# A change to a kernel

A Trainium2 kernel in raw Bass. Each change is traced through the code before it is run; then its result is given, and at the end why.

## The inputs

From the reference program:

~~~python
D_MODEL = 2048
BATCH = 1
SEQ = 256
DEPTH = 1
CHUNK = 64
PLE_DIM = 256
EPS = 1e-6
ATT_HEAD_DIM = 64
ATT_WIDTH = D_MODEL // 2
ATT_HEADS = ATT_WIDTH // ATT_HEAD_DIM
BAND_CHUNKS = 9
MAX_REL_DIST = 256
GLA_HEADS = 4
GLA_WIDTH = D_MODEL // 2
GLA_DV = GLA_WIDTH // GLA_HEADS
GLA_KEY_WIDTH = GLA_WIDTH // 2
GLA_DK = GLA_KEY_WIDTH // GLA_HEADS
GLA_GATE_RANK = 16
GLA_GATE_TAU = 16.0
MIX_WIDTH = ATT_WIDTH + GLA_WIDTH
IN_SPLITS = (ATT_WIDTH, ATT_WIDTH, ATT_WIDTH,
             GLA_KEY_WIDTH, GLA_KEY_WIDTH,
             GLA_WIDTH, GLA_WIDTH,
             GLA_GATE_RANK)
IN_PROJ_WIDTH = sum(IN_SPLITS)
D_FF = 5632
CONV_WIDTH = 3
HEAD_DIM = 64
A_Q_HEADS = 16
A_KV_HEADS = 4
A_GROUP = A_Q_HEADS // A_KV_HEADS
WINDOW = 128
B_HEADS = 16
BLOCK = 128
D_FF_2 = ((8 * D_MODEL // 3 + 255) // 256) * 256
A_Q_W = A_Q_HEADS * HEAD_DIM
A_KV_W = A_KV_HEADS * HEAD_DIM
B_W = B_HEADS * HEAD_DIM
IN_WIDTH = sum(IN_SPLITS_2)
_drawn_inputs = setup_inputs
def setup_inputs(seed=0):
    out = dict(first_inputs(seed))
    for name, value in second_inputs(seed + 1).items():
        if name != "x":
            out[name + "_2"] = value
    return out
def setup_inputs(seed=0):
    import zlib
    import numpy as np
    out = dict(_drawn_inputs(seed))
    spreads = {}
    factors = {'b_ffn_conv': 3.537,
     'norm_ple_w': 6.219,
     'norm_mix_g_2': 5.25,
     'sink_logits_2': 34.841,
     'norm_ffn_g_2': 4.071,
     'norm_final_g_2': 7.633}
    for name, (base, spread) in spreads.items():
        noise = np.random.default_rng([zlib.crc32(name.encode()), seed]).standard_normal(out[name].shape)
        drawn = base * np.exp(spread * noise) if base else spread * noise
        out[name] = __import__('jax').numpy.asarray(drawn.astype(out[name].dtype))
    for name, factor in factors.items():
        out[name] = (out[name] * factor).astype(out[name].dtype)
    return out
~~~

## The kernel

This version passes the check below. Parts that the changes do not touch are left out, as marked.

~~~python
from collections import namedtuple
from contextlib import ExitStack
import concourse.bass as bass
from concourse import mybir
F32 = mybir.dt.float32
F32R = mybir.dt.float32r
ACT = mybir.ActivationFunctionType
ALU = mybir.AluOpType
AXX = mybir.AxisListType.X
P = 128
T = 256
TB = T // P
D = 2048
KT = D // P
# ... lines 15 to 19 left out
HEADS = 16
PAIRS = HEADS // 2
# ... lines 22 to 25 left out
GLA_DV = 256
# ... lines 27 to 38 left out
FKT = FF // P
# ... lines 40 to 46 left out
C_OUT1 = C_IN1 + GATE1 // NT * 8
C_UP1 = C_OUT1 + D // NT * 8
C_DOWN1 = C_UP1 + 2 * FF // NT * 8
C_PROJ = C_DOWN1
C_PLE = C_PROJ + D // NT
C_IN2 = C_PLE + D // NT * 8
C_BR = C_IN2 + 8704 // NT * 8
C_OUT2 = C_BR + D // NT * 8
C_UP2 = C_OUT2 + D // NT * 8
# ... lines 56 to 68 left out
G_Y1 = G_X1 + 8
G_F1 = G_Y1 + 4
G_P = G_F1 + 8
G_PLE = G_P + 1
G_X2 = G_PLE + 8
G_M2 = G_X2 + 8
G_F2 = G_M2 + 8
X_PLE, X_NORM = 0, 4
N_IN1, N_F1, N_PLE, N_END1, N_IN2, N_F2, N_END2 = range(7)
# ... lines 78 to 95 left out
def landed(n):
    return sum(2 if m < C_OUT1 and (m - C_IN1) // 8 in QK_TILES else 1 for m in range(n % RING, n + 1, RING))
# ... lines 98 to 103 left out
Quad = namedtuple("Quad", "n half step j seven entry loads reused slots emptied rounded summed split opens ends")
def quads(stages, slots, between):
    made, loads = [], [0] * ENTRIES
    multiplied, rounded, summed, split = DOWN1[:4]
    for first_half, orders, at_end in stages:
        if made:
            multiplied, rounded, summed, split = [n + more for n, more in zip((multiplied, rounded, summed, split), between)]
        filled, at, behind = [0] * slots, FIRST_SLOT, [0] * ENTRIES
        for half, order in enumerate(orders):
            sevens = [i for i, (_, seven) in enumerate(order) if seven]
            for i, (j, seven) in enumerate(order):
# ... lines 115 to 131 left out
                made.append(Quad(len(made), first_half + half, i, j, seven, e, loads[e], behind[e], places, emptied,
                                 rounded, summed, split, i == group[0], i == group[-1]))
                behind[e] = split + 1
# ... lines 135 to 141 left out
    sevens, eights = iter(sevens), iter(eights)
# ... lines 143 to 180 left out
OUT_SEVENS, PLE_SEVENS = 3, 2
OUT_MERGES, PLE_MERGES = 8, 8
OUT1 = Counts(0, 0, 0, 0, 0, 0)
DOWN1 = behind_counts(OUT1, OUT_SEVENS, OUT_MERGES)
ACT_STEPS = 10
SLOTS, FIRST_SLOT, ENTRIES = 15, 4, 3
# ... lines 187 to 191 left out
UP_BETWEEN = [sum(n) for n in zip(out_counts(PLE_SEVENS), out_counts(OUT_SEVENS), UP_COUNTS)]
QUADS = quads(((0, ORDERS[0], True), (2, ORDERS[1], False)), SLOTS, UP_BETWEEN)
QUADS1, QUADS2 = QUADS[:2 * PER_HALF], QUADS[2 * PER_HALF:]
LAST = QUADS1[-1]
PLE = Counts(multiplied_by(LAST.n), LAST.rounded + 1, LAST.summed, LAST.split + 1, DOWN1.copied + 2, DOWN1.merged + 16)
OUT2 = behind_counts(PLE, PLE_SEVENS, PLE_MERGES)
UP_USED, UP_ROUNDED, UP_SUMMED, UP_SPLIT, UP_COPIED, UP_MERGED = behind_counts(OUT2, OUT_SEVENS, OUT_MERGES)
# ... lines 199 to 208 left out
def two_blocks_kernel(nc, x, p, norm_mix_w, w_in, rel_bias, w_gate_up, b_gate, gla_norm_w, w_out, norm_ffn_w,
# ... lines 210 to 212 left out
    with ctx:
# ... lines 214 to 236 left out
        A = sb("A", [P, KT, 2, T], F32R)
        AH, AL = A[:, :, 0, :], A[:, :, 1, :]
# ... lines 239 to 249 left out
        base = place[0] + (-place[0]) % 512
# ... lines 251 to 285 left out
        gnw = sb("gnw", [P, GLA_DV // P], at=o2 + 32000)
        QT1 = sb("QT1", [P, PAIRS, T], at=o1)
        KT1 = sb("KT1", [P, PAIRS, T], at=o2)
# ... lines 289 to 295 left out
        ZH = sb("ZH", [P, KT, T], F32R, at=o1)
        ZL = sb("ZL", [P, KT, T], F32R, at=o2)
# ... lines 298 to 310 left out
        SR = sb("SR", [P, 2, 7 * P], at=tail)
# ... lines 312 to 328 left out
        ASH = sb("ASH", [P, 2, 4 * P], F32R, at=base + (FKT + 32) * T * 4)
        ASL = sb("ASL", [P, 2, 4 * P], F32R, at=base + 32 * T * 4)
        ASF = sb("ASF", [P, 2, 4 * P], at=base + 32 * T * 4)
# ... lines 332 to 343 left out
        buffers1 = out_buffers("out1", OUT_SEVENS, base + 8192, (base + 28672, o2 + 16384), base + 16384, o2 + 24576, base)
        buffers_ple = out_buffers("ple", PLE_SEVENS, base + 28672, (free2, free2 + 8192), free2 + 16384, free2 + 22528,
                                  free2 + 28672)
        ple_gate = sb("ple_gate", [P, TB, NT], at=o3 + 4096)
        buffers2 = out_buffers("out2", OUT_SEVENS, free2, (base + (FKT + 36) * T * 4, free2 + TB * 2 * D * 4), tail,
# ... lines 349 to 362 left out
        QT2 = sb("QT2", [P, PAIRS, T], at=stationary + 16384)
# ... lines 364 to 375 left out
        QK3 = sb("QK3", [P, PAIRS, 2, T], at=stationary + 16384)
# ... lines 377 to 388 left out
        MH = sb("MH", [P, KT, T], F32R, at=base)
        ML = sb("ML", [P, KT, T], F32R, at=base + 16384)
# ... lines 391 to 398 left out
        turned, turned_hi, turned_lo = sem("turned"), sem("turned_hi"), sem("turned_lo")
# ... lines 400 to 430 left out
        o_full, o_hi, o_lo = sem("o_full"), sem("o_hi"), sem("o_lo")
# ... lines 432 to 450 left out
        q_hi, q_sum, q_lo, q_used = sem("q_hi"), sem("q_sum"), sem("q_lo"), sem("q_used")
# ... lines 452 to 457 left out
        def gain(w, kt):
            return gnw[:, kt % 2:kt % 2 + 1] if w is gnw else nw[:, w, kt:kt + 1]
# ... lines 460 to 499 left out
        def _(sp):
# ... lines 501 to 552 left out
            out_weights(w_out, C_OUT1, OUT1, OUT_SEVENS)
# ... lines 554 to 578 left out
            for q in QUADS1:
# ... lines 580 to 585 left out
                if q.half == 1 and q.step == 12:
# ... lines 587 to 595 left out
            out_weights(w_ple_gate, C_PLE, PLE, PLE_SEVENS)
# ... lines 597 to 600 left out
            out_weights(w_out2, C_OUT2, OUT2, OUT_SEVENS)
# ... lines 602 to 712 left out
        def _(pe):
            def chunk(H, L, kt, base, j, a, first, last, it=None, per=0, into=acc):
# ... lines 715 to 717 left out
                for k in range(CHUNK_KT):
                    if n < 2:
                        pe.wait_ge(*((first_lo, n + 1), (lo_done, n + 1))[k])
                    if n == 0:
                        pe.wait_ge(*((first_xlo, 1), (turned_lo, 1))[k])
                    for tb in range(TB):
# ... lines 724 to 726 left out
                        pe.matmul(o, H[:, kt + k, cols], WH[:, s, k], start=begin, stop=False)
                        pe.matmul(o, H[:, kt + k, cols], WL[:, s, k], start=False, stop=False)
                        mm = pe.matmul(o, L[:, kt + k, cols], WH[:, s, k], start=False, stop=end)
                mm.then_inc(chunk_used, 1)
            def tile(H, L, nk, base, j0, a, count, it=None, per=0, each=1, kt0=0, between=None, groups=None, into=acc):
                if into is acc:
                    pe.wait_ge(acc_free[a], count if it is None else count + each * it)
                for q in range(nk // CHUNK_KT):
                    if groups is not None and base + j0 + q:
                        pe.wait_ge(turned_lo, groups + kt0 // 2 + q + 1)
                    chunk(H, L, kt0 + CHUNK_KT * q, base, j0 + q, a, q == 0, q == nk // CHUNK_KT - 1, it, per, into)
                    if between is not None:
                        between(q)
            def turn(src, group, gs, ready=None, every=False):
                for g in gs:
# ... lines 742 to 746 left out
                    if n >= 4:
                        pe.wait_ge(turned_lo, n - 3)
# ... lines 749 to 760 left out
            def turned_tile(src, group, H, L, nk, base, a, count, ready=None, ahead=False, also=None):
# ... lines 762 to 770 left out
                tile(H, L, nk, base, 0, a, count, groups=group, between=rest)
            def out_seven(H, L, n, j, k, sevens, closes, o, buffers, free):
                cols, first, last = [slice(tb * P, (tb + 1) * P) for tb in range(TB)], k == 0, k == sevens - 1
                wh, wl, sh, sl = four(WH, n), four(WL, n), buffers.high, buffers.low[k % 2]
# ... lines 775 to 778 left out
                def raw(into, kt, tb, h, l, begin, end):
                    return product(into, H[:, kt, cols[tb]], L[:, kt, cols[tb]], h, l, begin, end)
                def summed(into, m, h, l, begin, end):
                    at = slice(m * P, (m + 1) * P)
                    return product(into, buffers.ah[:, j, at], buffers.al[:, j, at], h, l, begin, end)
# ... lines 784 to 797 left out
            def out_tiles(src, group, H, L, base, count, ready, o, sevens, buffers, banks_read, after):
                order, places = out_order(sevens), out_places(sevens)
                last = [max(i for i, (r, j) in enumerate(order) if r == role and j >= sevens) for role in range(2)]
                turned_tile(src, group, H, L, KT, base, 0, pair(count, 0), ready, True)
                pe.wait_ge(acc_free[1], pair(count, 1))
                for i, (role, j) in enumerate(order):
                    if i in places:
                        out_seven(H, L, base + 8 + i, j, places.index(i), sevens, i == places[-1] and i > last[0], o, buffers,
                                  pair(count, 0) + 1)
                    elif i - 1 not in places:
                        chunk(H, L, 2 * j, base + 8, i, 1 - role, i == 0,
                              (i == last[role] and (role or i > places[-1]), i == last[role]))
                def behind(q):
                    if q == 0:
                        pe.wait_ge(merged, o.merged + banks_read)
                    after(q)
                tile(H, L, KT, base, 24, 1, pair(count, 1) + 1, between=behind)
# ... lines 815 to 870 left out
            tile(AH, AL, KT, C_IN1, 0, 0, A_IN1, groups=G_X1, between=turn_next)
# ... lines 872 to 968 left out
            def band_slot(s):
# ... lines 970 to 973 left out
                if p is not None:
                    if p >= 2:
                        pe.wait_ge(o_lo, p - 1)
# ... lines 977 to 998 left out
            for n in range(1, GATE1 // NT):
                tile(AH, AL, KT, C_IN1 + 8 * n, 0, n % 2, A_IN1 + n // 2,
                     between=lambda q: in1_slot(8 * n + q))
            pe.wait_ge(o_lo, PAIRS)
            out_tiles(y1_cols, G_Y1 - 4, ZH, ZL, C_OUT1, A_OUT1, lambda n: (yg_done, n - 1), OUT1, OUT_SEVENS,
                      buffers1, 8, turn_ahead(x_cols, G_F1, slices_of(A_OUT1), 2, 6))
# ... lines 1005 to 1034 left out
            def last_groups(q):
                if q == 1:
                    turn(x_cols, G_F1, [6, 7], slices_of(A_OUT1))
                if q < 3:
                    pe.wait_ge(turned_lo, G_F1 + 2 * q + 4)
# ... lines 1040 to 1045 left out
            pe.wait_ge(turned_lo, G_F1 + 2)
# ... lines 1047 to 1092 left out
            def free_banks(q):
                if q.half % 2 and q.step == 0:
# ... lines 1095 to 1122 left out
            def projected(n):
# ... lines 1124 to 1128 left out
                pe.wait_ge(turned_lo, G_P + 1)
# ... lines 1130 to 1137 left out
            for n in range(D // NT):
                turn(x_cols, G_PLE, [n], whole_slices(0))
                projected(n)
            out_tiles(x_cols, G_PLE, AH, AL, C_PLE, A_PLE, whole_slices(0), PLE, PLE_SEVENS, buffers_ple, 5,
# ... lines 1142 to 1145 left out
            def turn_window(q):
                if q >= 4:
                    pe.wait_ge((qk_copied, qk_copied_v)[q % 2], PAIRS // 2 + (q - 4) // 2 + 1)
                if q < 4:
                    turn_four(PAIRS + q, lambda b, tb: PQ[:, tb, QA2 + (2 * q + b) * P:QA2 + (2 * q + b + 1) * P], q)
                else:
                    pe.wait_ge(kd_done, 7)
                    turn_four(PAIRS + q,
# ... lines 1154 to 1156 left out
            def window_slot(s):
# ... lines 1158 to 1160 left out
                if p is not None:
                    turn_weights(p, PAIRS + p, PB2, 1)
                p = pair_at(WINDOW_SLOTS, s)
                if p is not None:
                    if p == 0:
                        pe.wait_ge(qk_copied, PAIRS // 2 + 3)
                        pe.wait_ge(qk_copied_v, PAIRS // 2 + 3)
                    if p >= 2:
                        pe.wait_ge(o_lo, PAIRS + p - 1)
                    scores(p, PAIRS + p, QT2, KT2, lambda h: h // GROUP)
# ... lines 1171 to 1175 left out
                if q >= 0:
                    if q in (0, 2):
                        pe.wait_ge(o_lo, 2 * PAIRS - 1 + q // 2)
                    if q >= 4:
                        pe.wait_ge((qk_copied, qk_copied_v)[q % 2], PAIRS // 2 + 3 + (q - 4) // 2 + 1)
                    turn_four(PAIRS + 6 + q,
# ... lines 1182 to 1202 left out
            def stick_slot(s):
# ... lines 1204 to 1207 left out
                if p is not None:
                    pe.wait_ge((qk_copied, qk_copied_v)[p % 2], PAIRS // 2 + 3 + p // 2 + 1)
                    if p >= 2:
                        pe.wait_ge(o_lo, 2 * PAIRS + p - 1)
                    elif p == 0:
                        pe.wait_ge(qk_copied, PAIRS // 2 + 7)
                        pe.wait_ge(qk_copied_v, PAIRS // 2 + 7)
# ... lines 1215 to 1226 left out
            pe.wait_ge(o_lo, 3 * PAIRS)
            tile(AH, AL, KT // 2, C_BR, 0, 0, A_BR[0], into=tp)
            tile(AH, AL, KT // 2, C_BR, 4, 1, A_BR[1], kt0=KT // 2)
            with pe.Fori(1, D // NT - 1) as i:
                tile(AH, AL, KT // 2, C_BR, 0, 0, A_BR[0], i, 8)
                tile(AH, AL, KT // 2, C_BR, 4, 1, A_BR[1], i, 8, kt0=KT // 2)
# ... lines 1233 to 1237 left out
            tile(AH, AL, KT // 2, C_BR + 8 * n, 0, 0, A_BR[0] + n)
            tile(AH, AL, KT // 2, C_BR + 8 * n, 4, 1, A_BR[1] + n, kt0=KT // 2,
                 between=turn_ahead(m_cols, G_M2, slices_merged, 0))
            out_tiles(m_cols, G_M2, MH, ML, C_OUT2, A_OUT2, slices_merged, OUT2, OUT_SEVENS, buffers2, 8,
                      turn_ahead(x_cols, G_F2, slices_of(A_OUT2), 2))
# ... lines 1243 to 1256 left out
            turned_tile(x_cols, G_F2, AH, AL, KT, C_UP2, 0, A_UP2[0], slices_of(A_OUT2), ahead=True)
            tile(AH, AL, KT, C_UP2, 8, 1, A_UP2[1])
            def gate_up_seven(it, i, j, k, opens, ends, closes):
# ... lines 1260 to 1265 left out
                def raw(o, kt, tb, h, l, begin, end):
                    return product(o, AH[:, kt, cols[tb]], AL[:, kt, cols[tb]], h, l, begin, end)
# ... lines 1268 to 1285 left out
            def with_sevens(it):
# ... lines 1287 to 1289 left out
                for i, (a, j) in enumerate(order):
# ... lines 1291 to 1294 left out
                    elif i - 1 not in places:
                        chunk(AH, AL, 2 * j, C_UP2 + 16 * it, i, a, i == 0,
                              (i == last[a] and (a or i > places[-1]), i == last[a]))
                    turn_last(i)
            for it in range(1, FF // NT):
                if UP_SEVENS[it]:
                    with_sevens(it)
                else:
                    tile(AH, AL, KT, C_UP2 + 16 * it, 0, 0, A_UP2[0] + it, between=turn_h(it - 1, it == 1))
                    tile(AH, AL, KT, C_UP2 + 16 * it, 8, 1, A_UP2[1] + it)
# ... lines 1305 to 1307 left out
            for q in QUADS2[:-2]:
                free_banks(q)
                if q.half == 2 and q.step == 2:
# ... lines 1311 to 1314 left out
                else:
                    eight(q, turn_h(FF // NT - 1, False) if q.half == 2 and q.step == 0 else None)
# ... lines 1317 to 1326 left out
        def _(act):
# ... lines 1328 to 1338 left out
            def turn(H, group, gs, w=None):
                for g in gs:
                    n = group + g
                    act.wait_ge(turned, n + 1)
                    if w is None:
                        last = act.activation(H[:, 2 * g:2 * g + 2, :].rearrange("p a t -> p (a t)"), tp[:, n % 4, :],
                                              ACT.Copy)
                    else:
                        for k in range(2):
                            last = act.activation(H[:, 2 * g + k, :], tp[:, n % 4, k * T:(k + 1) * T], ACT.Copy,
                                                  scale=gain(w, 2 * g + k))
                    last.then_inc(turned_hi, 1)
            def squares(ready, norm, slices=range(4), junk=junk):
                for n in slices:
                    act.wait_ge(*ready(n))
                    if norm == 0 and n == 0:
                        act.wait_ge(sums_clear, 1)
                    if norm and n == 0:
                        act.wait_ge(sums, norm)
                    for tb in range(TB):
                        k = 8 * norm + 2 * n + tb
# ... lines 1360 to 1363 left out
            def sqrt_of(norm):
                act.wait_ge(mean, norm + 1)
                act.activation(sroot[:], smean[:], ACT.Sqrt).then_inc(root, 1)
            def hi_and_turn(base, j0, H, group, gs, w=None):
                for g in gs:
                    hi(base, [j0 + g - gs[0]])
                    turn(H, group, [g], w)
            def start(base, H, group, w, ready, norm, done=0):
                for n in range(4):
                    hi_and_turn(base, 4 + n, H, group, [4 + n], w)
                    if n >= done:
                        squares(ready, norm, [n])
                if done:
                    hi(base, [8])
                sqrt_of(norm)
# ... lines 1379 to 1383 left out
            def out_sums(base, k, o, buffers, between=None):
# ... lines 1385 to 1389 left out
                for m in range(2):
                    act.wait_ge(q_sum, o.summed + OUT_SUMS + 3 * k + 1 + 2 * m)
                    act.activation(buffers.high[:, 2 * m:2 * m + 2], buffers.sums[k % 2][:, 2 * m:2 * m + 2],
                                   ACT.Copy).then_inc(q_hi, 1)
            def out_chunks(base, o, sevens, buffers, behind_first=None, behind_pair=None):
                hi(base, [8])
                act.wait_ge(q_sum, o.summed + OUT_SUMS)
                act.activation(buffers.ah[:], buffers.af[:], ACT.Copy).then_inc(q_hi, 1)
                hi(base, [9])
                out_sums(base, 0, o, buffers, behind_first)
                hi(base, range(12, 14))
                out_sums(base, 1, o, buffers)
# ... lines 1402 to 1406 left out
                else:
                    out_sums(base, 2, o, buffers)
                    hi(base, range(20, 24))
                act.wait_ge(q_used, o.used + sevens)
                act.activation(buffers.p1[:, 0, :], tp[:, 0, :], ACT.Copy).then_inc(p1_copied, 1)
# ... lines 1412 to 1459 left out
            def out_hi(H, kt, p, g):
                act.wait_ge(o_full, g + 1)
                act.activation(H[:, kt, :], tp[:, banks(p)[0], 0:T], ACT.Copy).then_inc(o_hi, 1)
# ... lines 1463 to 1541 left out
            def band_slot(s):
# ... lines 1543 to 1549 left out
                if p is not None:
                    out_hi(ZH, p, p, p)
# ... lines 1552 to 1565 left out
            hi_and_turn(C_OUT1, 4, ZH, G_Y1 - 4, range(4, 8), gnw)
            out_chunks(C_OUT1, OUT1, OUT_SEVENS, buffers1, behind_pair=lambda: squares(slices_of(A_OUT1), N_F1, [0]))
            hi(C_OUT1, range(24, 28))
            squares(slices_of(A_OUT1), N_F1, [1])
            hi(C_OUT1, range(28, 30))
            hi_and_turn(C_OUT1, 30, AH, G_F1, range(5), 1)
            squares(slices_of(A_OUT1), N_F1, [2])
            hi_and_turn(C_OUT1, 35, AH, G_F1, [5], 1)
            hi(C_UP1, [4])
            turn(AH, G_F1, [6, 7], 1)
# ... lines 1576 to 1658 left out
            for q in QUADS1[3:]:
                roundings(q)
                if q.step == PER_HALF - 2:
                    copy_p1(q.half)
                if q.half == 1 and q.step in (13, 15):
                    n = (q.step - 13) // 2
# ... lines 1665 to 1669 left out
            turn(AH, G_PLE, [0], 2)
            act.wait_ge(q_used, multiplied_by(QUADS1[-1].n))
            hi(C_PROJ, [3])
            turn(AH, G_PLE, [1], 2)
            for n in range(D // NT):
# ... lines 1675 to 1678 left out
                if n < 2:
                    turn(AH, G_PLE, [2 + n], 2)
                hi(C_PROJ, [4 + n])
            start(C_PLE, AH, G_PLE, 2, whole_slices(0), N_PLE)
            def gate(a, it, first=False):
                act.wait_ge(inv_ready, N_PLE + 1)
                act.wait_ge(chunk_used, C_PLE + 8 * (a + 1) + 16 * it)
                if not first:
                    act.wait_ge(x_scaled, X_PLE + 2 * it + a)
                for tb in range(TB):
                    last = act.activation(GT[:, tb, :], acc[:, a, tb, :], ACT.Sigmoid, scale=inv[:, N_PLE, tb:tb + 1])
                last.then_inc(acc_free[a], 1)
            def gate_of_pair(role):
                act.wait_ge(merged, PLE.merged + (5, 7)[role])
                if role:
                    act.wait_ge(acc_free[0], A_PLE + 2)
                whole = (ple_gate, buffers_ple.p1)[role]
                for tb in range(TB):
                    last = act.activation(whole[:, tb, :], whole[:, tb, :], ACT.Sigmoid, scale=inv[:, N_PLE, tb:tb + 1])
                last.then_inc(merged, 1)
            out_chunks(C_PLE, PLE, PLE_SEVENS, buffers_ple, behind_first=lambda: gate(0, 0, first=True))
            gate_of_pair(0)
            hi(C_PLE, range(24, 28))
            gate_of_pair(1)
            for n in range(3):
                hi(C_PLE, [28 + n])
                if n < 2:
                    squares(slices_scaled(X_PLE), N_END1, [n])
            hi_and_turn(C_PLE, 31, XH, G_X2, range(4), 3)
            gate(1, 1)
            hi(C_PLE, [35])
# ... lines 1710 to 1717 left out
            def copy_window(q):
                m = PAIRS + q
# ... lines 1720 to 1727 left out
            for s in range(8 * (S_TILE - W_TILE)):
# ... lines 1729 to 1732 left out
                if p is not None:
                    copy_weights(p, PAIRS + p, PT2)
                p = pair_at(WINDOW_SLOTS, s - WEIGH)
                if p is not None:
                    out_hi(AH, p, p, PAIRS + p)
# ... lines 1738 to 1742 left out
                if q >= 0:
                    copy_pair(QT3, KT3, PAIRS + 6 + q, q, q % 4)
            act.wait_ge(inv_both, 1)
            def gates(n):
                a = (S_TILE + n) % 2
                act.wait_ge(chunk_used, C_IN2 + 8 * (S_TILE + n + 1))
                if n == 4:
                    act.wait_ge(o_full, 2 * PAIRS)
# ... lines 1751 to 1756 left out
            act.wait_ge(qk_turned, 2 * PAIRS + 6)
# ... lines 1758 to 1762 left out
            for s in range(8 * (IN2_TILES - S_TILE)):
                hi(C_IN2, [8 * S_TILE + 4 + s])
                p = pair_at(STICK_SLOTS, s - TRIANGLE)
                if p is not None:
                    for h in (2 * p, 2 * p + 1):
                        act.wait_ge(arg_full, h + 1)
                        act.wait_ge(o_full, 2 * PAIRS + p)
                        act.activation(SA[:, h % 2, :], tp[:, banks(p)[h % 2], 0:3 * P], ACT.Exp).then_inc(a_done, 1)
                p = pair_at(STICK_SLOTS, s - STICK_WEIGH)
                if p is not None:
                    out_hi(AH, PAIRS + p, p, 2 * PAIRS + p)
# ... lines 1774 to 1792 left out
            hi_and_turn(C_BR, 32, MH, G_M2, range(4))
            hi_and_turn(C_OUT2, 4, MH, G_M2, range(4, 8))
            out_chunks(C_OUT2, OUT2, OUT_SEVENS, buffers2)
            hi(C_OUT2, range(24, 30))
            hi_and_turn(C_OUT2, 30, AH, G_F2, range(4), 4)
            hi(C_OUT2, range(34, 36))
            start(C_UP2, AH, G_F2, 4, slices_of(A_OUT2), N_F2)
# ... lines 1800 to 1827 left out
            def up2(it, split, sums=0):
                base, places = C_UP2 + 16 * it, sevens_of(it)
                copy_at, silu_at = ((None, 11), (9, 13), (13, 15), (17, 18))[UP_SEVENS[it]]
                for i in range(8, 20):
# ... lines 1832 to 1840 left out
                    if it == 0 and i in (13, 17):
                        high, whole = ((ASH, ASF), (ASH2, ASF2))[i // 17]
                        act.wait_ge(q_sum, UP_SUMMED + (5, 10)[i // 17])
                        act.activation(high[:], whole[:], ACT.Copy).then_inc(q_hi, 1)
# ... lines 1845 to 1870 left out
            for q in QUADS2[2:]:
                roundings(q)
                if q.step == PER_HALF - 2:
                    copy_p1(q.half)
                if q.half == 3 and q.step in (3, 5):
                    squares(whole_slices(8), N_END2, [q.step // 2 - 1], junk2)
# ... lines 1877 to 1894 left out
        def _(dve):
            def lo(base, js, it=None, per=0):
                for j in js:
                    n = base + j
                    if n >= C_DOWN2:
                        continue
                    at = n if it is None else n + per * it
                    dve.wait_ge(hi_done, at + 1)
                    dve.tensor_tensor(WL[:, n % RING], WR[:, n % RING], WH[:, n % RING].bitcast(F32),
                                      ALU.subtract).then_inc(lo_done, 1)
            def turn(H, L, group, gs, w=None):
                for g in gs:
                    n = group + g
                    dve.wait_ge(turned_hi, n + 1)
                    if w is None:
                        last = dve.tensor_tensor(L[:, 2 * g:2 * g + 2, :].rearrange("p a t -> p (a t)"), tp[:, n % 4, :],
                                                 H[:, 2 * g:2 * g + 2, :].bitcast(F32).rearrange("p a t -> p (a t)"),
                                                 ALU.subtract)
                    else:
                        for k in range(2):
                            last = dve.scalar_tensor_tensor(
                                L[:, 2 * g + k, :], tp[:, n % 4, k * T:(k + 1) * T], gain(w, 2 * g + k),
                                H[:, 2 * g + k, :].bitcast(F32), ALU.mult, ALU.subtract)
                    last.then_inc(turned_lo, 1)
            def norm(n):
                dve.wait_ge(squared, 8 * (n + 1))
                dve.tensor_reduce(ssum[:], ss[:], AXX, ALU.add).then_inc(sums, 1)
                dve.wait_ge(sums, n + 1)
                dve.tensor_scalar(smean[:], ssum[:], 1.0 / D, EPS, ALU.mult, ALU.add).then_inc(mean, 1)
                dve.wait_ge(root, n + 1)
                dve.reciprocal(inv[:, n, :], sroot[:]).then_inc(inv_ready, 1)
                dve.wait_ge(inv_ready, n + 1)
# ... lines 1927 to 1932 left out
                dve.wait_ge(chunk_used, end + per * it)
                for tb in range(TB):
                    xs = X[:, tb, bass.ds(n * NT, NT)]
                    last = dve.tensor_tensor(xs, acc[:, a, tb, :], xs, ALU.add)
                last.then_inc(acc_free[a], 1)
            def lo_and_turn(base, j0, H, L, group, gs, w=None):
                for g in gs:
                    lo(base, [j0 + g - gs[0]])
                    turn(H, L, group, [g], w)
            def lo_pair(n):
# ... lines 1943 to 1962 stand in the diff
                if k > 1:
                    dve.wait_ge(q_used, o.used + k - 1)
                for m in (n, n + 1):
                    dve.wait_ge(w_loaded[m % RING], 16 * landed(m))
                dve.tensor_tensor(t[:, 0:2], r[:, 1:3], wide(r[:, 0:1], [P, 2, NT]), ALU.add).then_inc(q_sum, 1)
                dve.wait_ge(q_sum, at + 1)
# ... lines 1969 to 1976 stand in the diff
                                      buffers.high[:, 2 * m:2 * m + 2].bitcast(F32), ALU.subtract).then_inc(q_lo, 1)
            def out_merge(o, buffers, between):
                p1, q5, p7, p6 = [tp[:, k, :] for k in range(4)]
                x = [[X[:, tb, n * NT:(n + 1) * NT] for n in (1, 2)] for tb in range(TB)]
                g = buffers.p1[:, 0, :]
                dve.wait_ge(p1_copied, o.copied + 1)
                dve.tensor_tensor(g, p6, g, ALU.add).then_inc(merged, 1)
                dve.tensor_tensor(x[0][1], p1, x[0][1], ALU.add).then_inc(merged, 1)
                dve.tensor_tensor(x[0][0], q5, x[0][0], ALU.add).then_inc(merged, 1)
                dve.wait_ge(merged, o.merged + 3)
                dve.tensor_tensor(x[0][0], x[0][0], g, ALU.subtract).then_inc(merged, 1)
                between()
                dve.wait_ge(merged, o.merged + 4)
                dve.tensor_tensor(g, p7, g, ALU.add).then_inc(merged, 1)
                dve.tensor_tensor(x[1][0], q5, x[1][0], ALU.add).then_inc(merged, 1)
# ... lines 1992 to 2017 stand in the diff
                out_merge(o, buffers, lambda: lo(base, [23 if sevens == 3 else 20]))
                dve.wait_ge(merged, o.merged + 8)
                residual(1, 1, base + (20 if sevens == 3 else 18))
                lo(base, range(24 if sevens == 3 else 21, 28))
                residual(2, 0, base + 24)
                last()
                residual(3, 1, base + 32)
            dve.memset(neg_ones[:], -1.0).then_inc(ones_set, 1)
            dve.memset(smean[:], 0.0).then_inc(acc_free[0], 1)
            dve.memset(ss[:], 0.0).then_inc(sums_clear, 1)
# ... lines 2028 to 2033 left out
            dve.scalar_tensor_tensor(AL[:, 0, :], tp[:, 0, 0:T], gain(0, 0), AH[:, 0, :].bitcast(F32), ALU.mult,
                                     ALU.subtract).then_inc(first_xlo, 1)
            dve.wait_ge(turned_hi, 1)
            dve.scalar_tensor_tensor(AL[:, 1, :], tp[:, 2, 0:T], gain(0, 1), AH[:, 1, :].bitcast(F32), ALU.mult,
                                     ALU.subtract).then_inc(turned_lo, 1)
            dve.wait_ge(hi_done, 1)
            dve.tensor_tensor(WL[:, 0, 1], WR[:, 0, 1], WH[:, 0, 1].bitcast(F32), ALU.subtract).then_inc(lo_done, 1)
            turn(AH, AL, G_X1, [1], 0)
# ... lines 2042 to 2045 left out
            for n in range(2, 8):
                lo(C_IN1, [n])
                turn(AH, AL, G_X1, [n], 0)
            lo(C_IN1, [8])
            dve.wait_ge(vec_turned, 2)
            dve.tensor_copy(gnw[:], acc_bank(3)[:, 6 * KT:6 * KT + GLA_DV // P]).then_inc(gnw_in, 1)
# ... lines 2052 to 2056 left out
            norm(N_IN1)
# ... lines 2058 to 2073 left out
            def out_lo(H, L, kt, p, g):
                dve.wait_ge(o_hi, g + 1)
                dve.tensor_tensor(L[:, kt, :], tp[:, banks(p)[0], 0:T], H[:, kt, :].bitcast(F32),
                                  ALU.subtract).then_inc(o_lo, 1)
# ... lines 2078 to 2181 left out
            def band_slot(s):
# ... lines 2183 to 2197 left out
                if p is not None:
                    out_lo(ZH, ZL, p, p, p)
            for s in range(8, GATE1 // NT * 8):
                if s <= ROOT_SLOT + 1:
                    lo(C_IN1, [s + 4])
                    gla_slot(s)
                else:
                    band_slot(s)
                n = s // 8
                if s == 8:
                    scaled(to_p1(0), 0, C_IN1, 0, N_IN1)
                if s % 8 == 7 and n < R_TILES[0]:
                    scaled(to_p1(n), n % 2, C_IN1, n // 2, N_IN1)
                if s == SILU_SLOT + 1:
# ... lines 2212 to 2226 stand in the diff
            norm(N_F1)
            for tb in range(TB):
                last = dve.tensor_scalar(DG[:, tb, :], ident[:], inv[:, N_F1, tb:tb + 1], None, ALU.mult)
            last.then_inc(inv_spread, 1)
            dve.memset(ssum[:], 0.0).then_inc(h_lo, 1)
            lo(C_UP1, range(6, 8))
            def evac_u(a, half, it):
                dve.wait_ge(u_low, 4 * it + 2 * half + a + 1)
                dve.tensor_tensor(U[:, a], acc[:, a, :, 0:T], U[:, a], ALU.add).then_inc(acc_free[a], 1)
            def taps(a, half, it):
# ... lines 2237 to 2298 left out
            def start_sums(j):
                (a11, a21), (a12, a22) = [[CV[:, 0, k, tb * P:(tb + 1) * P] for tb in range(TB)] for k in range(2)]
# ... lines 2301 to 2304 left out
                dve.tensor_tensor(s1, a21, a22, ALU.subtract).then_inc(sums_made, 1)
                dve.tensor_tensor(s3, a11, a21, ALU.subtract).then_inc(sums_made, 1)
                dve.wait_ge(sums_made, 4 * j + 1)
                dve.tensor_tensor(s2, s1, a11, ALU.subtract).then_inc(sums_made, 1)
                dve.wait_ge(sums_made, 4 * j + 3)
                dve.tensor_tensor(s4, a12, s2, ALU.add).then_inc(sums_made, 1)
# ... lines 2311 to 2351 left out
            def behind(q):
                if q.half % 2 and q.step == 1:
                    dve.wait_ge(q_used, multiplied_by(q.n - 2))
                    add_plain(q.half - 1, 0)
                    add_plain(q.half - 1, 1)
                if q.step == PER_HALF - 2:
                    merge_first(q.half)
                elif q.step == PER_HALF - 1:
                    merge_second(q.half)
            for q in QUADS1[3:]:
                remainders(q)
                if q.half == 1 and q.step == PER_HALF - 3:
# ... lines 2364 to 2367 left out
                behind(q)
            turn(PTH, PTL, G_P, [0])
            dve.wait_ge(q_used, multiplied_by(QUADS1[-1].n) - 2)
            add_plain(1, 0)
            dve.wait_ge(q_used, multiplied_by(QUADS1[-1].n))
            add_plain(1, 1)
            turn(AH, AL, G_PLE, [0], 2)
            lo(C_PROJ, [2])
            turn(AH, AL, G_PLE, [1], 2)
            lo(C_PROJ, [3])
            for n in range(D // NT):
# ... lines 2379 to 2385 stand in the diff
                    dve.wait_ge(acc_free[n % 2], A_PLE + n // 2 + 1)
                else:
                    dve.wait_ge(merged, PLE.merged + (6, 8)[n - 1])
                cols = slice(n * NT, (n + 1) * NT)
                dve.tensor_tensor(whole[:], whole[:], PP[:, :, cols], ALU.mult).then_inc(g_mul, 1)
                dve.wait_ge(g_mul, n + 1)
                dve.tensor_tensor(X[:, :, cols], X[:, :, cols], whole[:], ALU.add).then_inc(x_scaled, 1)
            def merge_gate(between):
                n, (p1, g) = PLE.merged, [buffers_ple.p1[:, tb, :] for tb in range(TB)]
                q5, p7, p6 = [tp[:, k, :] for k in range(1, 4)]
                s0, s1 = [ple_gate[:, tb, :] for tb in range(TB)]
                dve.wait_ge(p1_copied, PLE.copied + 1)
                dve.tensor_tensor(g, p6, p1, ALU.add).then_inc(merged, 1)
                between()
                dve.wait_ge(chunk_used, C_PLE + (20 if PLE_SEVENS == 3 else 18))
                dve.wait_ge(merged, n + 1)
                dve.tensor_tensor(s0, acc[:, 1, 0, :], g, ALU.subtract).then_inc(merged, 1)
                dve.wait_ge(merged, n + 2)
                dve.tensor_tensor(g, p7, g, ALU.add).then_inc(merged, 1)
                dve.wait_ge(merged, n + 3)
                dve.tensor_tensor(s1, acc[:, 1, 1, :], g, ALU.subtract).then_inc(acc_free[1], 1)
                dve.tensor_tensor(s0, q5, s0, ALU.add).then_inc(merged, 1)
                dve.wait_ge(acc_free[1], A_PLE + 1)
                dve.tensor_tensor(s1, q5, s1, ALU.add).then_inc(merged, 1)
            def add_gate():
                dve.wait_ge(merged, PLE.merged + 6)
                dve.wait_ge(chunk_used, C_PLE + 24)
                for tb in range(TB):
# ... lines 2414 to 2422 stand in the diff
            lo(C_PLE, range(21, 23))
            gated(1, ple_gate)
            lo(C_PLE, range(23, 28))
            add_gate()
            gated(2, buffers_ple.p1)
            lo(C_PLE, range(28, 31))
            lo_and_turn(C_PLE, 31, XH, XL, G_X2, range(4), 3)
            gated(D // NT - 1)
            lo(C_PLE, [35])
            lo_and_turn(C_IN2, 4, XH, XL, G_X2, range(4, 8), 3)
            lo(C_IN2, [8])
            norm(N_END1)
# ... lines 2435 to 2443 left out
            norm(N_IN2)
# ... lines 2445 to 2473 left out
            def copy_window(q):
                m = PAIRS + q
# ... lines 2476 to 2485 left out
            for s in range(8 * (S_TILE - W_TILE)):
# ... lines 2487 to 2498 left out
                if p is not None:
                    out_lo(AH, AL, p, p, PAIRS + p)
                q = s - STICK_TURN
                if q >= 0:
                    copy_pair(QT3, KT3, PAIRS + 6 + q, q, q % 4)
# ... lines 2504 to 2513 left out
            for s in range(8 * (IN2_TILES - S_TILE)):
# ... lines 2515 to 2529 left out
                if p is not None:
                    out_lo(AH, AL, PAIRS + p, p, 2 * PAIRS + p)
# ... lines 2532 to 2537 left out
                dve.tensor_tensor(ga, acc[:, 0] if first is None else first, ga, ALU.mult).then_inc(acc_free[0], 1)
                second()
                dve.wait_ge(chunk_used, 8 * n + (C_BR + 8))
                dve.tensor_tensor(gb, acc[:, 1], gb, ALU.mult).then_inc(acc_free[1], 1)
                dve.wait_ge(acc_free[0], n + (A_BR[0] + 1))
                dve.wait_ge(acc_free[1], n + (A_BR[1] + 1))
                dve.tensor_tensor(ga, ga, gb, ALU.add).then_inc(m_ready, 1)
            merge(0, lambda: lo(C_BR, range(8, 12)), tp[:, 0:TB, :])
            with dve.Fori(1, D // NT - 1) as i:
                lo(C_BR, range(4, 8), i, 8)
# ... lines 2548 to 2556 stand in the diff
                dve.wait_ge(chunk_used, C_UP2 + 16 + 16 * it)
                if UP_SEVENS[it]:
                    dve.wait_ge(merged, UP_MERGED + merges_ahead(it) + 6)
                    for tb in range(TB):
                        dve.tensor_tensor(HB[:, tb, :], acc[:, 1, tb, :], HB[:, tb, :], ALU.add).then_inc(merged, 1)
                else:
                    dve.wait_ge(acc_free[0], A_UP2[0] + it + 1)
                for tb in range(TB):
                    if UP_SEVENS[it]:
                        dve.wait_ge(merged, UP_MERGED + merges_ahead(it) + 7 + tb)
                    up = HB[:, tb, :] if UP_SEVENS[it] else acc[:, 1, tb, :]
# ... lines 2568 to 2587 left out
            def sums_of_activations(whole, first, n):
                kts = slice(2 * first, 2 * first + 2 * whole.shape[1])
                dve.wait_ge(turned_lo, G_F2 + first + whole.shape[1])
                dve.tensor_tensor(whole[:].rearrange("p j (k t) -> p (j k) t", t=T), AH[:, kts, :].bitcast(F32),
                                  AL[:, kts, :].bitcast(F32), ALU.add).then_inc(q_sum, 1)
                a11, a21, a12, a22 = [whole[:, :, k * P:(k + 1) * P] for k in range(4)]
                dve.wait_ge(q_sum, UP_SUMMED + n + 1)
                dve.tensor_tensor(a22, a21, a22, ALU.subtract).then_inc(q_sum, 1)
                dve.wait_ge(q_sum, UP_SUMMED + n + 2)
                dve.tensor_tensor(a21, a11, a21, ALU.subtract).then_inc(q_sum, 1)
                dve.wait_ge(q_sum, UP_SUMMED + n + 3)
                dve.tensor_tensor(a11, a22, a11, ALU.subtract).then_inc(q_sum, 1)
                dve.wait_ge(q_sum, UP_SUMMED + n + 4)
                dve.tensor_tensor(a12, a12, a11, ALU.add).then_inc(q_sum, 1)
            def sums_of_blocks(n, k):
                r = four(WR, n)
                for m in (n, n + 1):
                    dve.wait_ge(w_loaded[m % RING], 16 * landed(m))
                if k:
                    dve.wait_ge(q_used, UP_USED + k)
                at = ACT_STEPS + 3 * k
                dve.tensor_tensor(USF[:, 0:2], r[:, 1:3], wide(r[:, 0:1], [P, 2, NT]), ALU.add).then_inc(q_sum, 1)
                dve.wait_ge(q_sum, UP_SUMMED + at + 1)
                dve.tensor_tensor(USF[:, 2], USF[:, 0], r[:, 2], ALU.add).then_inc(q_sum, 1)
                dve.wait_ge(q_sum, UP_SUMMED + at + 2)
                dve.tensor_tensor(USF[:, 3], USF[:, 2], r[:, 3], ALU.add).then_inc(q_sum, 1)
# ... lines 2614 to 2625 left out
            def make_sums(it, n):
                a11, a21, a12, a22 = [SR[:, 0:n, k * P:(k + 1) * P] for k in range(3, 7)]
                n = 4 * (SUM_J + it)
                dve.tensor_tensor(a22, a21, a22, ALU.subtract).then_inc(sums_made, 1)
                dve.wait_ge(sums_made, n + 1)
                dve.tensor_tensor(a21, a11, a21, ALU.subtract).then_inc(sums_made, 1)
                dve.wait_ge(sums_made, n + 2)
                dve.tensor_tensor(a11, a22, a11, ALU.subtract).then_inc(sums_made, 1)
                dve.wait_ge(sums_made, n + 3)
                dve.tensor_tensor(a12, a12, a11, ALU.add).then_inc(sums_made, 1)
            def up2(it, split, sums=0):
                base = C_UP2 + 16 * it
                places, sums_at = sevens_of(it), (None, 12, 13, 16)[UP_SEVENS[it]]
# ... lines 2639 to 2646 stand in the diff
                            gated_h(it)
                        split([i])
                    if i == sums_at:
                        gate_sums(it)
                    if it == 0 and i in (11, 15):
                        sums_of_activations((ASF, ASF2)[i // 15], (0, 2)[i // 15], (0, 5)[i // 15])
                    if it == 0 and i in (14, 18):
                        high, low, whole = ((ASH, ASL, ASF), (ASH2, ASL2, ASF2))[i // 18]
                        dve.wait_ge(q_hi, UP_ROUNDED + (1, 2)[i // 18])
                        dve.tensor_tensor(low[:], whole[:], high[:].bitcast(F32), ALU.subtract).then_inc(q_lo, 1)
                if UP_SEVENS[it] < 3:
                    gated_h(it)
                if UP_SEVENS[it + 1]:
                    k = sevens_ahead(it + 1)
                    sums_of_blocks(base + 20, k)
                    lo_pair(base + 20)
# ... lines 2663 to 2691 left out
            for q in QUADS2[2:]:
                remainders(q)
                behind(q)
                if q.half == 3 and q.step in (11, 13):
                    weight((q.step - 11) // 2)
# ... lines 2697 to 2748 left out
~~~

## The check

Each version is built for the chip and then run in the instruction-level simulator with its race detector on. The run must end, and the outputs must be finite and agree with the reference within bounds. A version can fail by a data race, a semaphore race, a deadlock, NaN or inf, wrong values, a read of memory that it has not written, or a refusal by the build. The simulator fills memory that was never written with NaN and refuses most reads of bytes that still belong to an earlier tile.

## Change 1, to the kernel above

~~~diff
--- before.py
+++ after.py
@@ -1943,20 +1943,23 @@
                 dve.wait_ge(hi_done, n + 2)
                 dve.tensor_tensor(four(WL, n)[:, 1:], four(WR, n)[:, 1:], four(WH, n)[:, 1:].bitcast(F32),
                                   ALU.subtract).then_inc(lo_done, 2)
-            def out_activations(H, L, o, buffers):
+            def out_activations(step, H, L, o, buffers):
                 whole, n = buffers.af, o.summed
                 kts = slice(0, 2 * whole.shape[1])
-                dve.tensor_tensor(whole[:].rearrange("p j (k t) -> p (j k) t", t=T), H[:, kts, :].bitcast(F32),
-                                  L[:, kts, :].bitcast(F32), ALU.add).then_inc(q_sum, 1)
                 a11, a21, a12, a22 = [whole[:, :, k * P:(k + 1) * P] for k in range(4)]
-                dve.wait_ge(q_sum, n + 1)
-                dve.tensor_tensor(a22, a21, a22, ALU.subtract).then_inc(q_sum, 1)
-                dve.wait_ge(q_sum, n + 2)
-                dve.tensor_tensor(a21, a11, a21, ALU.subtract).then_inc(q_sum, 1)
-                dve.wait_ge(q_sum, n + 3)
-                dve.tensor_tensor(a11, a22, a11, ALU.subtract).then_inc(q_sum, 1)
-                dve.wait_ge(q_sum, n + 4)
-                dve.tensor_tensor(a12, a12, a11, ALU.add).then_inc(q_sum, 1)
+                if step == 0:
+                    dve.tensor_tensor(whole[:].rearrange("p j (k t) -> p (j k) t", t=T), H[:, kts, :].bitcast(F32),
+                                      L[:, kts, :].bitcast(F32), ALU.add).then_inc(q_sum, 1)
+                elif step == 1:
+                    dve.wait_ge(q_sum, n + 1)
+                    dve.tensor_tensor(a22, a21, a22, ALU.subtract).then_inc(q_sum, 1)
+                    dve.wait_ge(q_sum, n + 2)
+                    dve.tensor_tensor(a21, a11, a21, ALU.subtract).then_inc(q_sum, 1)
+                elif step == 2:
+                    dve.wait_ge(q_sum, n + 3)
+                    dve.tensor_tensor(a11, a22, a11, ALU.subtract).then_inc(q_sum, 1)
+                    dve.wait_ge(q_sum, n + 4)
+                    dve.tensor_tensor(a12, a12, a11, ALU.add).then_inc(q_sum, 1)
             def out_blocks(base, k, o, buffers):
                 n, t, at = base + 8 + (2, 6, 10)[k], buffers.sums[k % 2], o.summed + OUT_SUMS + 3 * k
                 r = four(WR, n)
@@ -1969,8 +1972,7 @@
                 dve.tensor_tensor(t[:, 2], t[:, 0], r[:, 2], ALU.add).then_inc(q_sum, 1)
                 dve.wait_ge(q_sum, at + 2)
                 dve.tensor_tensor(t[:, 3], t[:, 2], r[:, 3], ALU.add).then_inc(q_sum, 1)
-            def out_low(base, k, o, buffers):
-                lo_pair(base + 8 + (2, 6, 10)[k])
+            def out_low(k, o, buffers):
                 for m in range(2):
                     dve.wait_ge(q_hi, o.rounded + 2 * k + m + 2)
                     dve.tensor_tensor(buffers.low[k % 2][:, 2 * m:2 * m + 2], buffers.sums[k % 2][:, 2 * m:2 * m + 2],
@@ -1992,26 +1994,33 @@
                 dve.wait_ge(merged, o.merged + 6)
                 dve.tensor_tensor(x[1][1], g, x[1][1], ALU.add).then_inc(merged, 1)
                 dve.tensor_tensor(x[1][0], x[1][0], g, ALU.subtract).then_inc(merged, 1)
-            def out_first(base, H, L, o, buffers):
-                out_activations(H, L, o, buffers)
-                lo(base, range(8, 10))
+            def out_first(base, H, L, o, buffers, turn_rest, behind=None):
+                for g in range(4, 8):
+                    out_activations(g - 4, H, L, o, buffers)
+                    turn_rest(g)
+                if behind is not None:
+                    behind()
+                out_blocks(base, 0, o, buffers)
+                lo(base, [8])
                 dve.wait_ge(q_hi, o.rounded + 1)
                 dve.tensor_tensor(buffers.al[:], buffers.af[:], buffers.ah[:].bitcast(F32), ALU.subtract).then_inc(q_lo, 1)
-                out_blocks(base, 0, o, buffers)
+                lo(base, [9])
             def out_rest(base, sevens, o, buffers):
-                lo(base, range(12, 14))
                 out_blocks(base, 1, o, buffers)
-                out_low(base, 1, o, buffers)
+                lo_pair(base + 14)
+                out_low(1, o, buffers)
                 lo(base, range(16, 18))
                 if sevens == 3:
                     out_blocks(base, 2, o, buffers)
-                    out_low(base, 2, o, buffers)
+                    lo_pair(base + 18)
+                    out_low(2, o, buffers)
                 else:
                     lo(base, range(18, 20))
-            def out_residuals(base, H, L, sevens, o, buffers, last):
-                out_first(base, H, L, o, buffers)
+            def out_residuals(base, sevens, o, buffers, last):
+                lo_pair(base + 10)
                 residual(0, 0, base + 8)
-                out_low(base, 0, o, buffers)
+                out_low(0, o, buffers)
+                lo(base, range(12, 14))
                 out_rest(base, sevens, o, buffers)
                 if sevens == 3:
                     lo(base, range(20, 23))
@@ -2212,15 +2221,16 @@
                     yg(R_TILES[0])
             yg(R_TILES[1])
             dve.wait_ge(gnw_in, 1)
-            lo_and_turn(C_OUT1, 4, ZH, ZL, G_Y1 - 4, range(4, 8), gnw)
+            dve.wait_ge(o_lo, PAIRS)
+            out_first(C_OUT1, ZH, ZL, OUT1, buffers1,
+                      lambda g: lo_and_turn(C_OUT1, g, ZH, ZL, G_Y1 - 4, [g], gnw))
             def last_lo(base, group, w, ahead=4):
                 def go():
                     lo(base, range(28, 30))
                     lo_and_turn(base, 30, AH, AL, group, range(ahead), w)
                     lo(base, range(30 + ahead, 36))
                 return go
-            dve.wait_ge(o_lo, PAIRS)
-            out_residuals(C_OUT1, ZH, ZL, OUT_SEVENS, OUT1, buffers1, last_lo(C_OUT1, G_F1, 1, 6))
+            out_residuals(C_OUT1, OUT_SEVENS, OUT1, buffers1, last_lo(C_OUT1, G_F1, 1, 6))
             lo(C_UP1, [4])
             turn(AH, AL, G_F1, [6, 7], 1)
             lo(C_UP1, [5])
@@ -2379,8 +2389,9 @@
                 if n < 2:
                     turn(AH, AL, G_PLE, [2 + n], 2)
                 lo(C_PROJ, [4 + n])
-            lo_and_turn(C_PLE, 4, AH, AL, G_PLE, range(4, 8), 2)
-            norm(N_PLE)
+            dve.wait_ge(turned_lo, G_PLE + PLE_SEVENS)
+            out_first(C_PLE, AH, AL, PLE, buffers_ple, lambda g: lo_and_turn(C_PLE, g, AH, AL, G_PLE, [g], 2),
+                      lambda: norm(N_PLE))
             def gated(n, whole=GT):
                 if n in (0, 3):
                     dve.wait_ge(acc_free[n % 2], A_PLE + n // 2 + 1)
@@ -2414,9 +2425,9 @@
                     whole = buffers_ple.p1[:, tb, :]
                     last = dve.tensor_tensor(whole, acc[:, 0, tb, :], whole, ALU.add)
                     last.then_inc(*((acc_free[0], 1) if tb else (merged, 1)))
-            dve.wait_ge(turned_lo, G_PLE + PLE_SEVENS)
-            out_first(C_PLE, AH, AL, PLE, buffers_ple)
-            out_low(C_PLE, 0, PLE, buffers_ple)
+            lo_pair(C_PLE + 10)
+            out_low(0, PLE, buffers_ple)
+            lo(C_PLE, range(12, 14))
             gated(0)
             out_rest(C_PLE, PLE_SEVENS, PLE, buffers_ple)
             merge_gate(lambda: lo(C_PLE, [20]))
@@ -2548,9 +2559,9 @@
                 merge(i, lambda: lo(C_BR, range(8, 12), i, 8))
             lo(C_BR, range(28, 32))
             merge(D // NT - 1, lambda: lo_and_turn(C_BR, 32, MH, ML, G_M2, range(4)))
-            lo_and_turn(C_OUT2, 4, MH, ML, G_M2, range(4, 8))
             dve.wait_ge(turned_lo, G_M2 + OUT_SEVENS)
-            out_residuals(C_OUT2, MH, ML, OUT_SEVENS, OUT2, buffers2, last_lo(C_OUT2, G_F2, 4))
+            out_first(C_OUT2, MH, ML, OUT2, buffers2, lambda g: lo_and_turn(C_OUT2, g, MH, ML, G_M2, [g]))
+            out_residuals(C_OUT2, OUT_SEVENS, OUT2, buffers2, last_lo(C_OUT2, G_F2, 4))
             lo_and_turn(C_UP2, 4, AH, AL, G_F2, range(4, 8), 4)
             norm(N_F2)
             def gated_h(it):
@@ -2639,8 +2650,8 @@
                 for i in range(8, 20):
                     if i in places:
                         k = sevens_ahead(it) + places.index(i)
+                        sums_of_blocks(base + i, k)
                         lo_pair(base + i)
-                        sums_of_blocks(base + i, k)
                         lo_sums(k)
                     elif i - 1 not in places:
                         if i == 18 and UP_SEVENS[it] == 3:
~~~

### Trace

1. The diff, hunk by hunk.
- `out_activations` gains `step`. Steps 0, 1 and 2 split the old body over `buffers.af` and `q_sum`.
- `out_low` loses `base` and its `lo_pair`.
- `out_first` runs a step and `turn_rest(g)` for g = 4..7, then `behind`, `out_blocks(base, 0)`, `lo 8`, `al`, `lo 9`.
- `out_rest` loses `lo 12..13` and calls `lo_pair` at base+14 and base+18.
- `out_residuals` starts with `lo_pair(base + 10)`, then the residual, `out_low` and `lo 12..13`.
- Call sites for OUT1, PLE and OUT2: activation sums begin before groups 4..7 are turned. For PLE, `norm` becomes `behind` and `lo 12..13` precedes `gated(0)`.
- `up2`: `sums_of_blocks` now precedes `lo_pair`.

2. Does `q_sum` keep its count? Step 0 increments once, step 1 twice, step 2 twice and step 3 (g = 7) not at all: 5 in total. `out_blocks` waits for `at + 1`, with `at = o.summed + OUT_SUMS + 3 * k`; five is the old body's total too. ACT waits for `o.summed + OUT_SUMS` before rounding `af`, so it starts only after the fifth increment. The in-place chain keeps its waits n+1, n+2, n+3 and n+4, each ahead of its dependent operation. The Trainium skill (VectorE) warns that a same-engine read after write needs a semaphore, and all four are there. The turns in between touch AH/AL, ZH/ZL or MH/ML upper groups, not `af`.

3. Is the input of step 0 written? `kts = slice(0, 2 * whole.shape[1])`.
- OUT1: three sevens give kt 0..5. Those are attention pairs, written by `out_hi(ZH, p, p, p)` and `out_lo`. `dve.wait_ge(o_lo, PAIRS)` stands before `out_first`, and each `out_lo` waited for `o_hi`. Groups 4..7 write kt 8..15 and are not read.
- PLE: kt 0..3, groups 0 and 1. The moved `dve.wait_ge(turned_lo, G_PLE + PLE_SEVENS)` asks for two groups; DVE has turned [0], [1], [2], [3] by then.
- OUT2: kt 0..5, groups 0..2. The last merge turned groups 0..3, and `G_M2 + OUT_SEVENS` asks for three.
No missing writer and no wait on a later instruction of DVE.

4. Does the early write of `af` strike something still in use? The `out_buffers` body is left out, so exact placement is not printed. For OUT1 the addresses given are in base..base+36863 and o2+16384 upward; ZL ends at o2+16384, and no printed tile that PE still reads occupies a listed buffer start. `yg` is issued earlier in DVE order and all eight outputs have passed `o_lo`. For OUT2 the last merge waited for `chunk_used`, so the branch products are finished; groups 4..7 are still to be transposed out of the merged columns, whose address is unprinted.

5. The PLE case has the further question of whether `projected(3)` may still read its operands. DVE runs `lo(C_PROJ, [4 + n])` to n = 3, waiting for `hi_done` C_PROJ+8. ACT issues that rounding at the end of its own n = 3 trip, after left-out lines 1675 to 1678. DVE's loop contains no evacuation of the projection, so those ACT lines are its likely place; they are not printed. No printed line establishes an overlap, so the question leaves only residual risk.

6. Can `out_blocks(base, 0)` wait for ever ahead of `lo(base, [8])`? It waits for `w_loaded` of base+10 and base+11. Their ring slots are those of base+10-RING and base+11-RING. Even at RING = 4 these are base+6 and base+7, whose `lo` ran at g = 6 and g = 7. Blocks 8 and 9 sit in other slots. A later load into slots 10/11 must still await the remainders, because `lo_pair(base + 10)` follows the sums. Thus `landed(m)` cannot be overtaken through that path. k = 0 has no `q_used` wait.

7. Handshake with ACT. ACT does hi 8, waits for the fifth sum, writes `ah`, does hi 9, then `out_sums(0)`, then hi 12..13. DVE does lo 8, waits for `q_hi` rounded+1, writes `al`, does lo 9, then `lo_pair(10)`. All sums that ACT asks for were issued before DVE's first wait on these roundings. `al` depends on the completed `af` through ACT's wait. `lo_done` still rises in ascending order: 8, 9, 10+11, 12, 13, 14+15, 16, 17, 18+19 (18, 19 in PLE).

8. Does `lo_pair(base + 10)` before `residual(0, 0, base + 8)` close a cycle? The residual releases acc 0 for the seven. `lo_pair` needs the roundings of 10 and 11; at RING = 4 those need chunks base+6 and base+7 used, which belong to the first tile. PE has remainders through base+7 and all groups by then. PE's seven at 10 needs the residual, but neither rounding needs that seven. The residual therefore follows.

9. PLE: `lo 12..13` before `gated(0)`. `gated(0)` multiplies after ACT's gate on acc 0; ACT itself frees acc 0 with `last.then_inc(acc_free[a], 1)`. Its waits are `inv_ready` N_PLE+1 and `chunk_used` C_PLE+8. Roundings 12 and 13 come after `out_sums(0)`, whose needs `q_sum` 6..8 are met. At RING = 4 they would need chunks base+8 and base+9, whose remainders are issued. `gated(0)` is not needed for either. `norm(N_PLE)` runs after turn 7, while ACT's `start` turns 4..7 and then calls `sqrt_of`, so both sides meet before `out_chunks`.

10. `out_rest`, middle and last trips. For k = 1: sums of 14/15, remainder pair 14, low part, lo 16..17. For k = 2: the wait `q_used >= o.used + 1` guards sums[0]; seven 0 has its high, low and `al` all issued. The order of sums before pair is as before in both trips.

11. `up2`. `sums_of_blocks` waits for its loads and, for k > 0, `q_used >= UP_USED + k`. This asks for sevens 0..k-1, whose pairs and `lo_sums` DVE issued earlier; none needs pair k. Raw blocks are now read before `lo_done` rises, which only tightens reuse. `lo_sums(k)` still follows both. ACT's pair rounding depends on loads and used chunks, not on pair k's remainder.

12. Weighing. Counts, operands and waits agree in all three stages, and no cycle was found. The riskiest new access is the early write of `af`, above all in PLE and OUT2, where placement is partly unprinted. Its inputs are closed by `turned_lo` and `o_lo`. A hidden alias of something still in use could give a data race, but no printed line shows one. The forecast is a pass.

Verdict before the run: it passes the check (chance of passing: 82 in 100).

### Result

The version passed the check. It also gave the right result on a Trainium2 chip.

## Why change 1 passed

A near version deadlocked:

~~~text
DeadlockException: Deadlock detected!
simulate(): machine quiescent with 51 timeline(s) still parked — deadlock:
  core 0 I-14942: parked on SemWait { wait: SyncWait { sync_type: semaphore, id: 123, ant_name: Some("mean"), wait_mode: sem_ge_imm, wait_value: Some(3), wait_reg: None }, receive_overhead_ns: 8 }
  core 0 I-19091: parked on SemWait { wait: SyncWait { sync_type: semaphore, id: 104, ant_name: Some("hi_done"), wait_mode: sem_ge_imm, wait_value: Some(317), wait_reg: None }, receive_overhead_ns: 7 }
[cut]
~~~

From that version to this one:

~~~diff
--- before.py
+++ after.py
@@ -1995,8 +1995,10 @@
                 dve.tensor_tensor(x[1][1], g, x[1][1], ALU.add).then_inc(merged, 1)
                 dve.tensor_tensor(x[1][0], x[1][0], g, ALU.subtract).then_inc(merged, 1)
-            def out_first(base, H, L, o, buffers, turn_rest):
+            def out_first(base, H, L, o, buffers, turn_rest, behind=None):
                 for g in range(4, 8):
                     out_activations(g - 4, H, L, o, buffers)
                     turn_rest(g)
+                if behind is not None:
+                    behind()
                 out_blocks(base, 0, o, buffers)
                 lo(base, [8])
@@ -2389,6 +2391,6 @@
                 lo(C_PROJ, [4 + n])
             dve.wait_ge(turned_lo, G_PLE + PLE_SEVENS)
-            out_first(C_PLE, AH, AL, PLE, buffers_ple, lambda g: lo_and_turn(C_PLE, g, AH, AL, G_PLE, [g], 2))
-            norm(N_PLE)
+            out_first(C_PLE, AH, AL, PLE, buffers_ple, lambda g: lo_and_turn(C_PLE, g, AH, AL, G_PLE, [g], 2),
+                      lambda: norm(N_PLE))
             def gated(n, whole=GT):
                 if n in (0, 3):
~~~

The easiest place to break was the PLE stage, where DVE work moved ahead of a norm that ACT waits for. ACT's `start(C_PLE, ...)` turns groups 4 to 7, issues its squares and then, in `sqrt_of`, runs `act.wait_ge(mean, norm + 1)`. Only after that does `out_chunks` reach `hi(base, [8])`. On DVE, `lo(base, [8])` waits for that rounding. So `norm(N_PLE)` must be issued before it. The lines that keep this are `if behind is not None: behind()`, placed ahead of `out_blocks` and `lo(base, [8])`, and the argument `lambda: norm(N_PLE)`.

The near version called `norm(N_PLE)` after `out_first`. Its message fits. `N_PLE` is 2, so ACT is parked on `mean` at 3 (I-14942). `hi_done` at 317 (I-19091) is `C_PLE + 9` if `C_PLE` is 308. That value follows from the printed sums if `C_IN1` is 0, `NT` 512, `GATE1` 6144 and `FF` 5632; these four are not printed in the kernel, though the reference's `D_FF` and input splits agree with the last two. Each engine's next step stood behind the other's wait. The message does not name engines; the pairing follows from the printed waits and from the repair, which moves only this norm.

OUT1 and OUT2 need no such hook: ACT enters `out_chunks` there without `start`, and their norms come later on both engines. The rule comes from the code's waits, with the message confirming it.

The trace in hindsight. The forecast was right. Step 9 decided it: "both sides meet before out_chunks". It could have added that DVE's `norm` also precedes `lo(base, [8])`; step 7 lists that handshake without the `mean` wait. 

Steps 4 and 5 rested on the left-out `out_buffers` body and ACT's projection lines. Steps 6, 8 and 9 assumed a `RING` of 4, which is not printed. The simulator pass settles the alias doubt in steps 4 and 5 for its race detector, and the deadlock doubts for this program. The chip run separately gave the right result, though it does not prove that no race exists.

To carry over. When work on one engine is moved ahead of a norm whose steps alternate between two engines, check that the norm's `mean` increment is still issued before any wait on a rounding that the other engine makes only after its own wait on `mean`. Do this for each call site, since here only PLE needed it.
